# A change to a kernel

A Trainium2 kernel in raw Bass. Each change is traced through the code before it is run; then its result is given, and at the end why.

## The inputs

From the reference program:

~~~python
D_MODEL = 2048
BATCH = 1
SEQ = 512
DEPTH = 1
DEC_BATCH = 8
DEC_SEQ = 8
PAST_LEN = 2048
PAGE_SIZE = 128
D_CONV = D_MODEL // 2
CONV_GROUPS = 8
CONV_W = 31
HEAD_DIM = 128
N_HEADS = (D_MODEL // 2) // HEAD_DIM
N_KV_HEADS = 2
D_ATTN = N_HEADS * HEAD_DIM
D_MIX = D_CONV + D_ATTN
KV_W = N_KV_HEADS * HEAD_DIM
N_IDX_HEADS = 16
IDX_DIM = 64
TOPK_MAX = 256
Q_BLOCK = 128
ROPE_THETA = 10000.0
D_FF = 5632
FFN_CONV_W = 3
EPS = 1e-6
IN_SIZES = [D_CONV, D_CONV, D_ATTN, KV_W, KV_W, N_IDX_HEADS * IDX_DIM, IDX_DIM, N_IDX_HEADS]
IN_SPLITS = [sum(IN_SIZES[:i + 1]) for i in range(len(IN_SIZES) - 1)]
N_IN = sum(IN_SIZES)
kernel_name = 'hymba_conformer_dsa_convffn_step'
_drawn_inputs = setup_inputs
def setup_inputs(seed: int = 0) -> dict:
    key = jax.random.key(seed)
    ks = jax.random.split(key, 32)
    f32 = jnp.float32
    nrm = lambda k, shp, s: jax.random.normal(k, shp, f32) * s
    n_pages = PAST_LEN // PAGE_SIZE
    n_used = DEC_BATCH * n_pages
    n_pool = n_used + max(1, n_used // 4)
    page_table = jax.random.permutation(ks[0], n_pool)[:n_used].reshape(DEC_BATCH, n_pages).astype(jnp.int32)
    D = D_MODEL
    return {
        'x_prompt': nrm(ks[1], (BATCH, SEQ, D), 1.0),
        'x_sample': nrm(ks[2], (DEC_BATCH, DEC_SEQ, D), 1.0),
        'cache_k': nrm(ks[3], (DEPTH, n_pool, PAGE_SIZE, N_KV_HEADS, HEAD_DIM), 1.0),
        'cache_v': nrm(ks[4], (DEPTH, n_pool, PAGE_SIZE, N_KV_HEADS, HEAD_DIM), 1.0),
        'cache_kidx': nrm(ks[5], (DEPTH, n_pool, PAGE_SIZE, IDX_DIM), 1.0),
        'state_conv': nrm(ks[6], (DEPTH, DEC_BATCH, CONV_W - 1, D_CONV), 0.5),
        'state_ffn': nrm(ks[7], (DEPTH, DEC_BATCH, FFN_CONV_W - 1, 2 * D_FF), 1.0),
        'page_table': page_table,
        'c_prompt': nrm(ks[8], (BATCH, D), 1.0),
        'c_sample': nrm(ks[9], (DEC_BATCH, D), 1.0),
        'norm1': 1.0 + nrm(ks[10], (DEPTH, D), 0.02),
        'w_ada': nrm(ks[11], (DEPTH, D, 6 * D), 0.5 * D ** -0.5),
        'b_ada': nrm(ks[12], (DEPTH, 6 * D), 0.02),
        'w_in': nrm(ks[13], (DEPTH, D, N_IN), D ** -0.5),
        'g_q': 1.0 + nrm(ks[14], (DEPTH, HEAD_DIM), 0.02),
        'g_k': 1.0 + nrm(ks[15], (DEPTH, HEAD_DIM), 0.02),
        'w_dw_a': nrm(ks[16], (DEPTH, CONV_W, D_CONV), CONV_W ** -0.5),
        'b_dw_a': nrm(ks[17], (DEPTH, D_CONV), 0.02),
        'gn_g': 1.0 + nrm(ks[18], (DEPTH, D_CONV), 0.02),
        'gn_b': nrm(ks[19], (DEPTH, D_CONV), 0.02),
        'g_o': 1.0 + nrm(ks[20], (DEPTH, HEAD_DIM), 0.02),
        'w_out': nrm(ks[21], (DEPTH, D_MIX, D), D_MIX ** -0.5),
        'norm2': 1.0 + nrm(ks[22], (DEPTH, D), 0.02),
        'w_up': nrm(ks[23], (DEPTH, D, 2 * D_FF), D ** -0.5),
        'w_dw_f': nrm(ks[24], (DEPTH, FFN_CONV_W, 2 * D_FF), FFN_CONV_W ** -0.5),
        'b_dw_f': nrm(ks[25], (DEPTH, 2 * D_FF), 0.02),
        'w_down': nrm(ks[26], (DEPTH, D_FF, D), D_FF ** -0.5),
    }
def setup_inputs(seed=0):
    import zlib
    import numpy as np
    out = dict(_drawn_inputs(seed))
    spreads = {}
    factors = {'g_q': 8.0,
     'g_k': 2.809,
     'b_dw_a': 8.0,
     'gn_g': 38.73,
     'gn_b': 37.044,
     'g_o': 27.162,
     'norm2': 7.809,
     'b_dw_f': 8.0}
    for name, (base, spread) in spreads.items():
        noise = np.random.default_rng([zlib.crc32(name.encode()), seed]).standard_normal(out[name].shape)
        drawn = base * np.exp(spread * noise) if base else spread * noise
        out[name] = __import__('jax').numpy.asarray(drawn.astype(out[name].dtype))
    for name, factor in factors.items():
        out[name] = (out[name] * factor).astype(out[name].dtype)
    return out
~~~

## The kernel

This version passes the check below. Parts that the changes do not touch are left out, as marked.

~~~python
import numpy as np
import concourse.bass as bass
from concourse import mybir
from contextlib import ExitStack
F32 = mybir.dt.float32
F32R = mybir.dt.float32r
BF16 = mybir.dt.bfloat16
I32 = mybir.dt.int32
ACT = mybir.ActivationFunctionType
ALU = mybir.AluOpType
AX = mybir.AxisListType
D, SEQ, DB, DS = 2048, 512, 8, 8
# ... lines 13 to 37 left out
U_IDX = U_ADA + 8 * 8
U_MIX = U_IDX + 9 * 2
U_QKV = U_MIX + 8 * 12
U_ADB = U_QKV + 12 * 2
# ... lines 42 to 44 left out
def const_table():
# ... lines 46 to 53 left out
    def rot(d, n):
        r = np.zeros((n, n), np.float32)
        for m in range(n):
            lo = m % d < d // 2
            r[m + d // 2 if lo else m - d // 2, m] = -1.0 if lo else 1.0
# ... lines 59 to 98 left out
class Tally:
    def __init__(self, base, i=0, per=0):
        self.base, self.i, self.per = base, i, per
        self.whole = ADA1 if base < U_QKV else ADA1 + ADA2 if base < U_ADB else ADA1 + ADA2 + ADA3
        self.whole_per = 8 if U_MIX <= base < U_QKV else 0
    def slot(self, k, n):
        assert self.per % n == 0
        return (self.base + k) % n
    def turn(self, k, n):
        return (self.base + k) // n + self.i * (self.per // n)
    def index(self, k):
        if self.whole_per:
            assert k % 3 == 0
            return self.base - self.whole + k // 3 + self.i * (self.per - self.whole_per)
        return self.base - self.whole + k + self.i * self.per
# ... lines 114 to 134 left out
def layer_program(nc, x_prompt, x_sample, cache_k, cache_v, cache_kidx, state_conv, state_ffn, page_table,
# ... lines 136 to 138 left out
    V, A, G = nc.vector, nc.scalar, nc.gpsimd
    mm, tr = nc.tensor.matmul, nc.tensor.transpose
    ctx = ExitStack()
    with ctx:
# ... lines 143 to 165 left out
        raw = sb("raw", [128, 4, 1024])
        whi = sb("whi", [128, 2, 1024], F32R)
        wlo = sb("wlo", [128, 2, 1024], F32R)
# ... lines 169 to 272 left out
        s_hi, s_lo, s_used, s_au = sem("s_hi"), sem("s_lo"), sem("s_used"), sem("s_au")
# ... lines 274 to 345 left out
        def _(sp):
            def taken(n):
                sp.wait_ge(s_lo, n + 1)
            def multiplied(n):
                sp.wait_ge(s_au, n + 1)
            def weight(u, k, src, width):
                sp.dma_start(raw[:, u.slot(k, 4), :].rearrange("p (k n) -> p k n", n=width), src)\
                    .then_inc(s_raw[u.slot(k, 4)], 16)
            def chunk(u, k, mat, col, width=128, before=None):
                for h in range(2):
                    if before:
                        before(h)
                    else:
                        taken(u.index(k + h) - 4)
                    s = u.slot(k + h, 4)
                    sp.dma_start(raw[:, s, 0:8 * width].rearrange("p (k n) -> p k n", n=width),
# ... lines 362 to 394 left out
            def half(u, k, h, mat, col):
                s = u.slot(k, 4)
                sp.dma_start(raw[:, s, :].rearrange("p (k n) -> p k n", n=128),
# ... lines 398 to 400 left out
            def mix(i):
                u = Tally(U_MIX, i, 12)
                ada_done = lambda m: multiplied(ADA1 + 8 * i + m)
                if i == 0:
                    before = [lambda k=k: taken(u.index(0) - 4 + k) for k in range(4)]
                else:
                    before = [lambda: ada_done(-3), lambda: taken(u.index(0) - 1), lambda: ada_done(-2), lambda: ada_done(-1)]
# ... lines 408 to 418 left out
                taken(u.index(0))
# ... lines 420 to 424 left out
                taken(u.index(3))
# ... lines 426 to 430 left out
                taken(u.index(6))
# ... lines 432 to 447 left out
            u = Tally(U_QKV)
            n = ADA1 + ADA2
            before = [lambda: multiplied(n - 3), lambda: taken(u.index(0) - 1), lambda: multiplied(n - 2), lambda: multiplied(n - 1)]
# ... lines 451 to 463 left out
            for n in range(8):
                ada(Tally(U_ADB + 8 * n), 0, 16 + n, lambda m: taken(Tally(U_OUT).index(m) - 4) if n == 0 and m < 4
                    else multiplied(ADA1 + ADA2 + 8 * n + m - 4))
                if n == 0:
                    sp.wait_ge(s_used, Tally(U_OUT).index(0) + 2)
# ... lines 469 to 475 left out
                src = x_prompt[0, n * 128:n * 128 + 128, :] if n < 4 else x_sample.rearrange("b t d -> (b t) d")
                sp.dma_start(xN2[0:128 if n < 4 else NS, n % 2, :], src).then_inc(s_x2[n % 2], 16)
            for c in range(2):
                chunk(Tally(U_OUT), 2 * c, wout, 128 * c, before=lambda h: multiplied(ADA1 + ADA2 + ADA3 - 4 + 2 * c + h))
            with sp.Fori(1, 8) as i:
                for c in range(2):
                    chunk(Tally(U_OUT, i, 4), 2 * c, wout, i * 256 + 128 * c)
            def up_units(u, k, g, j, rows_of=None):
                for v in range(2):
                    def before(h):
                        taken(u.index(k + 2 * v + h) - 4)
                        if rows_of is not None and h + v == 0:
                            rows_ready(rows_of)
                    chunk(u, k + 2 * v, wup, g * (GT * 128) + (v * DFF + j * 128), before=before)
            def down_unit(u, k, g, m):
                taken(u.index(k) - 4)
                weight(u, k, rows(wdn[bass.ds(g * (GT * 128), GT * 128), m * 256:m * 256 + 256], GT), 256)
            def rows_ready(g):
                sp.wait_ge(s_foe, 3 * g + 4)
            def ffn_out(g, par):
                for v in range(2):
                    cs = bass.ds(g * (GT * 128) + v * DFF, GT * 128)
                    sp.dma_start(nffn_s[0].rearrange("b r c -> (b r) c")[:, cs].rearrange("r (j c) -> j r c", c=128),
                                 foS[64 * v:64 * v + 64, par, :]).then_inc(s_foo[par], 16)
                    sp.dma_start(nffn_p[0, 0, :, cs].rearrange("r (j c) -> j r c", c=128),
                                 foP[8 * v:8 * v + 8, par, :]).then_inc(s_foo[par], 16)
            for h in range(8):
                sp.dma_start(sN[16 * h:16 * h + 16, :], state_ffn[0].rearrange("b r c -> (b r) c")
                             [:, h * SN_T * 128:(h + 1) * SN_T * 128]).then_inc(s_sn, 16)
            for j in range(GT):
                up_units(Tally(U_FFN), 4 * j, 0, j)
            def group(u, g, par):
                up_units(u, 0, g + 1, 0)
                for m in range(8):
                    down_unit(u, 4 + m, g, m)
                up_units(u, 12, g + 1, 1)
                up_units(u, 16, g + 1, 2, rows_of=g)
                ffn_out(g, par)
                up_units(u, 20, g + 1, 3)
            with sp.Fori(0, 5) as r:
                group(Tally(U_FFN + 16, r, 48), 2 * r, 0)
                group(Tally(U_FFN + 40, r, 48), 2 * r + 1, 1)
            for m in range(8):
                down_unit(Tally(U_FFN + 256), m, 10, m)
            rows_ready(10)
            ffn_out(10, 0)
            for n in range(KT):
                sp.wait_ge(s_ye, n + 1)
                cs = slice(n * 128, n * 128 + 128)
                sp.dma_start(y_p[0, :, cs].rearrange("(t p) c -> p t c", p=128),
                             yst[n % 4].rearrange("p (t c) -> p t c", c=128)).then_inc(s_yo[n % 4], 16)
                sp.dma_start(y_s.rearrange("b t d -> (b t) d")[:, cs], yss[:, n % 4, :]).then_inc(s_yo[n % 4], 16)
            sp.wait_ge(s_end, 16)
            sp.wait_ge(s_kio, 32)
            sp.wait_ge(s_ao, 8 * 32)
            sp.wait_ge(s_vo, 4 * 32)
            sp.wait_ge(s_foo[0], 16 + 6 * 64)
            sp.wait_ge(s_foo[1], 16 + 5 * 64)
            for n in range(4):
                sp.wait_ge(s_yo[n], 4 * 32)
        @block.gpsimd
        def _(pool):
            G.memset(ones[:, :], 1.0).then_inc(s_ready, 1)
            G.memset(csT[:, :, NC:], 0.0).then_inc(s_ready, 1)
            def lo(u, k, n, width=1024):
                for m in range(k, k + n):
                    pool.wait_ge(s_hi, u.index(m) + 1)
                    for a in range(0, width, width // 4):
                        last = G.tensor_tensor(wlo[:, u.slot(m, 2), a:a + width // 4], raw[:, u.slot(m, 4), a:a + width // 4],
                                               whi[:, u.slot(m, 2), a:a + width // 4].bitcast(F32), ALU.subtract)
                    last.then_inc(s_lo, 1)
            with pool.Fori(0, 4) as i:
                lo(Tally(U_IDX, i, 4), 0, 4)
            lo(Tally(U_IDX), 16, 2, 640)
            pool.wait_ge(s_pt, 16)
            pool.wait_ge(s_X, KT)
            for n in range(1, 32, 2):
                kid_load(pool, n)
            def conv_rows(i):
                pool.wait_ge(s_ae, i + 1)
# ... lines 556 to 567 stand in the diff
            for b in range(DB):
                w(pool, s_dv, b - 1)
                pages_of(pool, lambda k: Vp[:, b % 2, k, :], cache_v, b, 0, PAGES, s_vp[b % 2])
            with pool.Fori(0, 8) as i:
                lo(Tally(U_OUT, i, 4), 0, 4)
            with pool.Fori(0, 2) as i:
                lo(Tally(U_FFN, i, 8), 0, 8)
            with pool.Fori(0, 31) as i:
                lo(Tally(U_FFN + 16, i, 8), 0, 8)
        @block.scalar
        def _(act):
            act.dma_start(cst[:, :], consts[:, 0:n_small]).then_inc(s_cst, 16)
            a = cols["ident"][0]
            act.dma_start(ident, consts[:, a:a + 128]).then_inc(s_cst, 16)
            a = cols["rep"][0]
            act.dma_start(rep32[:, :], consts[0:NS, a:a + 512]).then_inc(s_cst, 16)
            vec = [(0, norm1[0], 16), (16, norm2[0], 16), (B_DWA, b_dw_a[0], 8), (GN_G, gn_g[0], 8), (GN_B, gn_b[0], 8),
                   (G_Q, g_q[0], 1), (G_K, g_k[0], 1), (G_O, g_o[0], 1)]
            for r, src, n in vec:
                act.dma_start(vN[r:r + n, 0, :], src.rearrange("(r c) -> r c", c=128)).then_inc(s_vec, 16)
            act.dma_start(vN[0:96, 1, :], b_ada[0].rearrange("(r c) -> r c", c=128)).then_inc(s_vec, 16)
            act.dma_start(vN[0:88, 2, :], b_dw_f[0].rearrange("(r c) -> r c", c=128)).then_inc(s_vec, 16)
            wa = w_dw_a[0].rearrange("k (i c) -> (k i) c", c=128)
            act.dma_start(vN[:, 3, :], wa[0:128, :]).then_inc(s_vec, 16)
            act.dma_start(vN[0:120, 4, :], wa[128:248, :]).then_inc(s_vec, 16)
            wf = w_dw_f[0].rearrange("k (i c) -> k i c", c=128)
            for k in range(3):
                act.dma_start(vN[0:88, 5 + k, :], wf[k]).then_inc(s_vec, 16)
            for n in range(5):
                src = x_prompt[0, n * 128:n * 128 + 128, :] if n < 4 else x_sample.rearrange("b t d -> (b t) d")
                act.dma_start(xN[0:128 if n < 4 else NS, n, :], src).then_inc(s_x[n], 16)
            act.dma_start(ptab[:, :], page_table.rearrange("b p -> (b p)").rearrange("(a n) -> a n", a=1))\
                .then_inc(s_pt, 16)
            c0 = cols["cos64"][0]
            act.dma_start(tab[:, :, :], consts[:, c0:c0 + 2 * T].rearrange("p (a t) -> p a t", a=2)).then_inc(s_tab, 16)
            act.wait_ge(s_c, 32)
            A.activation(cN[:, :], cN[:, :], ACT.Silu).then_inc(s_silu, 1)
            def hi(u, k, n=1, width=1024):
                for m in range(k, k + n):
                    act.wait_ge(s_raw[u.slot(m, 4)], (u.turn(m, 4) + 1) * 16)
                    act.wait_ge(s_used, u.index(m) + 1)
                    A.activation(whi[:, u.slot(m, 2), 0:width], raw[:, u.slot(m, 4), 0:width], ACT.Copy)\
                        .then_inc(s_hi, 1)
            def ada_sums(nth, bk=4):
                act.wait_ge(s_au, 8 * nth + 8)
                A.activation(adr[:, :], bank(bk), ACT.Copy).then_inc(s_adr, 1)
            def ada_rows(nb, nth, bk=4):
                ada_sums(nth, bk)
                ada_out(nb, nth, bk)
            def ada_out(nb, nth, bk=4):
                act.wait_ge(s_adt, nth + 1)
                for j in range(4):
                    last = A.activation(adaT[:, bass.ds(nb * 4 + j, 1), :], bank(bk + 1, 128, j * NC, j * NC + NC),
                                        ACT.Identity, bias=vT[:, 1, bass.ds(nb * 4 + j, 1)])
                last.then_inc(s_ade, 1)
            def norm_squares(X):
                for k in range(KT):
                    w(act, s_ssq, k - 1)
                    A.activation(sq[:, k % 2, :], X[:, k, :], ACT.Square).then_inc(s_sq, 1)
                act.wait_ge(s_ssq, KT)
                A.activation(halves(rstd[:, :]), pair(6), ACT.Sqrt, bias=eps[:, 0:1], scale=1.0 / D).then_inc(s_sqr, 1)
            def operand_hi(n0, k0=0, k1=KT):
                for k in range(k0, k1):
                    act.wait_ge(s_ht, n0 * KT + k + 1)
                    A.activation(XH[:, k, :], tmp[:, k % 2, :], ACT.Copy).then_inc(s_hh, 1)
            act.wait_ge(s_vTe, 2)
            ada_rows(4, 0)
            act.wait_ge(s_xe, 17)
            ada_rows(5, 1)
            act.wait_ge(s_xe, 20)
            act.wait_ge(s_ready, 4)
            norm_squares(xT)
            for n in (2, 3):
                ada_rows(4 + n, n)
            for n in range(4):
                ada_rows(n, 4 + n)
                operand_hi(0, 4 * n, 4 * n + 2)
                if n == 3:
                    hi(Tally(U_IDX), 0, 2)
                operand_hi(0, 4 * n + 2, 4 * n + 4)
# ... lines 648 to 689 left out
            def mix(i):
                u = Tally(U_MIX, i, 12)
# ... lines 692 to 704 left out
                act.wait_ge(s_used, u.index(3) + 3)
# ... lines 706 to 709 left out
                if i < 7:
                    hi(Tally(U_MIX, i + 1, 12), 0)
                else:
                    hi(Tally(U_QKV), 0)
                state_in(i)
            hi(Tally(U_MIX), 0)
# ... lines 716 to 723 left out
            u = Tally(U_QKV)
# ... lines 725 to 799 left out
            def up_evac(u, k, g, j, v):
                e = 8 * g + 2 * j + v
                ch = g * GT + (j + v * FT)
                act.wait_ge(s_used, u.index(k) + 3)
# ... lines 804 to 890 left out
        def _(pe):
            pe.sem_inc(s_used, 2)
            def unit(u, m, dst, k0, first, last, width=128, kts=8, k_from=0, nn=0, stride=None, opH=None, opL=None, inc=True,
# ... lines 894 to 896 left out
                for k in range(k_from, kts):
# ... lines 898 to 900 left out
                    h, l = whi[:, s, a:a + width], wlo[:, s, a:a + width]
# ... lines 902 to 911 left out
            def gemm(u, k, slot, rows_=128, operand_from=None, quarter=None, middle=None, last_quarter=None):
                for m in range(2):
                    pe.wait_ge(s_lo, u.index(k + m) + 1)
# ... lines 915 to 928 left out
            def ada_unit(u, k, m, bk=4):
                s = u.slot(k + m, 4)
                pe.wait_ge(s_raw[s], (u.turn(k + m, 4) + 1) * 16)
                for kt in (2 * m, 2 * m + 1):
                    g = 32 * (kt % 4)
                    ins = mm(ps_all[g:g + 32, bk, :], csT[:, kt, :], raw[:, s, kt % 2 * 512:kt % 2 * 512 + 512],
# ... lines 935 to 1087 left out
            def part(u, k, slot, m):
                pe.wait_ge(s_lo, u.index(k) + 1)
# ... lines 1090 to 1101 left out
            def mix(i):
                u = Tally(U_MIX, i, 12)
# ... lines 1104 to 1149 left out
            u = Tally(U_QKV)
# ... lines 1151 to 1340 left out
            def down(u, k, g, par, m, kts=GT, k_from=0):
                gh = lambda kk, t: gH[:, slot_of(par, kk), t * TH:t * TH + TH]
                gl = lambda kk, t: gL[:, slot_of(par, kk), t * TH:t * TH + TH]
                pe.wait_ge(s_lo, u.index(k) + 1)
# ... lines 1345 to 1394 left out
        def _(dve):
            link = Chain(dve, s_dve)
            TT, TS, STT = V.tensor_tensor, V.tensor_scalar, V.scalar_tensor_tensor
# ... lines 1398 to 1429 left out
            def operand(n0, sh, scaled):
                at0 = n0 * 2 * KT
                for k in range(KT + 1):
                    if scaled and k % 4 == 0 and k < KT:
                        dve.wait_ge(s_ade, 5 + k // 4)
                    if k < KT:
                        t = tmp[:, k % 2, :]
                        src = xT[:, k, :] if scaled else x1T[:, k, :]
                        if not scaled:
                            link(TT(t, src, rstd[:, :], ALU.mult))
                            src = t
                        TS(t[:, 0:SEQ], src[:, 0:SEQ], modA[:, k, 0:1], adaT[:, sh + k, 0:1], ALU.mult, ALU.add)
                        link(TT(by8(t[:, SEQ:T]), by8(src[:, SEQ:T]), modA[:, k, 1:].unsqueeze(2).to_broadcast([128, DB, DS]),
                                ALU.mult))
                        TT(by8(t[:, SEQ:T]), by8(t[:, SEQ:T]), adaT[:, sh + k, 1:].unsqueeze(2).to_broadcast([128, DB, DS]),
                           ALU.add).then_inc(s_ht, 1)
                    if k:
                        dve.wait_ge(s_hh, n0 * KT + k)
                        TT(XL[:, k - 1, :], tmp[:, (k - 1) % 2, :], XH[:, k - 1, :].bitcast(F32), ALU.subtract).then_inc(s_X, 1)
# ... lines 1449 to 1452 left out
            for k in range(KT):
                last = TT(xT[:, k, :], xT[:, k, :], rstd[:, :], ALU.mult)
# ... lines 1455 to 1459 left out
            def rope64(slot, v, dst):
                dve.wait_ge(s_rot, v)
                TT(tmp[:, slot, :], tmp[:, slot, :], COS, ALU.mult)
                link(TT(halves(rstd[:, :]), pair(6), halves(SIN), ALU.mult))
                TT(dst, tmp[:, slot, :], rstd[:, :], ALU.add).then_inc(s_rope, 1)
# ... lines 1465 to 1468 left out
            evac(Tally(U_IDX).index(1), 0)
            evac(Tally(U_IDX).index(3), 1)
            with dve.Fori(1, 4) as i:
                link.enter(i, 1, 2)
                for c in range(2):
                    rope64(c, 2 * i + (c - 1), qiT[:, bass.ds(2 * i + (c - 2), 1), :].rearrange("p a t -> p (a t)"))
                    dve.wait_ge(s_rope, 2 * i + (c - 1))
                    evac(Tally(U_IDX, i, 4).index(2 * c + 1), c)
                link.leave(3)
            rope64(0, 7, qiT[:, 6, :])
            dve.wait_ge(s_rope, 7)
            evac(Tally(U_IDX).index(17), 0, 80)
            rope64(1, 8, qiT[:, 7, :])
            dve.wait_ge(s_rope, 8)
            for_sample = lambda q: q[:, :, SEQ:T].rearrange("p c (b t) -> p b c t", t=DS)
            dve.wait_ge(s_qsw, 1)
            by_head = qiD[:, :, :, :].rearrange("p b (c o) t -> p b c o t", o=2)
            for p, o_ in ((0, 0), (64, 1)):
                for b in range(DB):
                    own, sw = qiT[p:p + 64, :, SEQ + 8 * b:SEQ + 8 * b + 8], bank(1).rearrange("p (c n) -> p c n", c=8)
                    V.tensor_copy(by_head[p:p + 64, b, :, o_, :], own)
                    V.tensor_copy(by_head[p:p + 64, b, :, 1 - o_, :], sw[p:p + 64, :, 8 * b:8 * b + 8])
            dve.wait_ge(s_kw, 1)
            V.tensor_copy(wN[:, :, :], bank(2, 128, 0, 64).rearrange("p (n h) -> p n h", h=16))
            V.tensor_copy(m1[:, :], bank(2, 128, 64, 128))
            link(V.memset(W8[:, :, :], 0.0))
            for b in range(DB):
                last = TT(W8[:, b, b * 8:b * 8 + 8], m1[:, b * 8:b * 8 + 8], cc("tmask"), ALU.mult)
            last.then_inc(s_kwv, 1)
            dve.wait_ge(s_rot, 9)
            TT(halves(sq[:, 0, :]), pair(4), halves(COS), ALU.mult)
            link(TT(halves(rstd[:, :]), pair(6), halves(SIN), ALU.mult))
            TT(kiT[:, :], sq[:, 0, :], rstd[:, :], ALU.add).then_inc(s_rope, 1)
            dve.wait_ge(s_kit, 1)
            V.tensor_copy(stage[:, 0:256], bank(3, 128, 0, 256))
            V.tensor_copy(kS[:, 0:64], bank(3, NS, 256, 320)).then_inc(s_kie, 1)
            for n in range(48):
                j, h = n // 16, n % 16
                S = (j + 2) * 128
                dve.wait_ge(s_ir, n + 1)
                wt = wN[:, j + 1, h:h + 1]
                if h == 0:
                    TS(scP[:, j, 0:S], rel[:, n % 2, 0:S], wt, None, ALU.mult).then_inc(s_ia, 1)
                else:
                    STT(scP[:, j, 0:S], rel[:, n % 2, 0:S], wt, scP[:, j, 0:S], ALU.mult, ALU.add).then_inc(s_ia, 1)
                dve.wait_ge(s_ia, n + 1)
            for j in range(3):
                dg = scP[:, j, (j + 1) * 128:(j + 2) * 128]
                last = TT(dg, dg, cc("tri"), ALU.add)
            link(last)
            for t in range(32):
                dve.wait_ge(s_dt, t + 1)
                if t >= 4:
                    dve.wait_ge(s_ds, 2 * t - 6)
                V.tensor_copy(kTb[:, t % 4, :], bank(5, 128, 0, 256)).then_inc(s_de, 1)
            dve.wait_ge(s_da, 40)
            for ch in range(4):
                V.tensor_copy(scD[:, ch * 512:ch * 512 + 512], bank(ch, NS))
            TT(scD[:, PAST:NEW], bank(5, NS, 0, DS), cc("tri8", NS), ALU.add).then_inc(s_scD, 1)
            dve.wait_ge(s_scD, 1)
            def bearer():
                V.memset(dum[:, :], 0.0)
            def take_prompt():
                bearer()
                for j in range(3):
                    last = V.max(out=mx8[:, j, :], in_=scP[:, j, 0:(j + 2) * 128])
                link(last)
                bearer()
                for j in range(3):
                    s = scP[:, j, 0:(j + 2) * 128]
                    last = V.match_replace(out=s, in_to_replace=mx8[:, j, :], in_values=s, imm_value=TAKEN)
                link(last)
            def take_sample():
                bearer()
                link(V.max(out=mx8[0:NS, 3, :], in_=scD[:, :]))
                bearer()
                link(V.match_replace(out=scD[:, :], in_to_replace=mx8[0:NS, 3, :], in_values=scD[:, :], imm_value=TAKEN))
            def inverse(slot, s_root, v):
                dve.wait_ge(s_root, v)
                V.reciprocal(rs[:, slot, 0:5], rs[:, slot, 0:5]).then_inc(s_rq, 1)
            def norm_group(i):
                dve.wait_ge(s_bc, i + 1)
                dve.wait_ge(s_yc, i + 1)
                TT(convT[:, i, 0:SEQ], yc[:, 0:SEQ], bank(6), ALU.mult)
                TT(convT[:, i, SEQ:T], yc[:, SEQ:T], bank(7, 128, 0, NS), ALU.mult).then_inc(s_yn, 1)
# ... lines 1554 to 1561 stand in the diff
                TT(hist[:, 30:30 + TH], bank(2, 128, 0, TH), sg[:, 0:TH], ALU.mult)
                TT(hist[:, 30 + TH:], bank(3, 128, 0, SEQ - TH), sg[:, TH:SEQ], ALU.mult)
                link(TT(yS[:, :], bank(3, 128, SEQ - TH, TH), sg[:, SEQ:T], ALU.mult))
                V.tensor_copy(hs[:, :, CW - 1:], by8(yS[:, :])).then_inc(s_a, 1)
                dve.wait_ge(s_a, i + 1)
                bias = vT[:, 0, i + B_DWA:i + B_DWA + 1]
# ... lines 1568 to 1573 stand in the diff
                    if k == 4:
                        dve.wait_ge(s_ste, i + 1)
                        TT(prod[:, :, :, :], windows(), taps, ALU.mult).then_inc(s_ps, 1)
                    if k == 6:
                        dve.wait_ge(s_ps, 3 * i + 1)
                        V.tensor_reduce(out=own, in_=prod[:, :, :, :].rearrange("p b t k -> p (b t) k"), axis=AX.X, op=ALU.add)\
                            .then_inc(s_ps, 1)
                    if k == 8:
                        dve.wait_ge(s_ps, 3 * i + 2)
# ... lines 1583 to 1588 stand in the diff
                        norm_group(i - 1)
                    if k % 2 == 0:
                        dve.wait_ge(s_pe_, 16 * i + k // 2)
                        STT(even, hist[:, k:k + SEQ], w_tap(i, k), even, ALU.mult, ALU.add).then_inc(s_pe_, 1)
                    else:
                        dve.wait_ge(s_po, 15 * i + k // 2)
                        STT(odd, hist[:, k:k + SEQ], w_tap(i, k), odd, ALU.mult, ALU.add).then_inc(s_po, 1)
                dve.wait_ge(s_pe_, 16 * i + 16)
                dve.wait_ge(s_po, 15 * i + 15)
# ... lines 1598 to 1605 stand in the diff
                slot = m % 2
                dve.wait_ge(s_rot, m + 10)
                dve.wait_ge(s_qq, m + 1)
                link.hold(STT(tmp[:, slot, :], tmp[:, slot, :], v0(G_K if m < 2 else G_Q), COS, ALU.mult, ALU.mult))
                link(TT(halves(rstd[:, :]), pair(6), halves(SIN), ALU.mult))
                link(TT(tmp[:, slot, :], tmp[:, slot, :], rstd[:, :], ALU.add))
            def head(m):
                slot, dst = m % 2, kT[:, m, :] if m < 2 else qT[:, m - 2, :]
                dve.wait_ge(s_bc, 8 + m + 1)
                TT(dst[:, 0:SEQ], tmp[:, slot, 0:SEQ], bank(4), ALU.mult)
                TT(dst[:, SEQ:T], tmp[:, slot, SEQ:T], bank(5, 128, 0, NS), ALU.mult).then_inc(s_rope, 1)
                dve.wait_ge(s_rope, m + 10)
            def rows_out(dst_p, dst_s, n):
                dve.wait_ge(s_vt, n)
                V.tensor_copy(dst_p, bank(6).rearrange("p (n d) -> p n d", d=128))
                V.tensor_copy(dst_s, bank(7, NS, 0, 128)).then_inc(s_ve, 1)
            stage4 = stage[:, :].rearrange("p (n d) -> p n d", d=128)
            u = Tally(U_QKV)
            evac(u.index(3), 1)
            for n in range(3):
                take_prompt()
            take_sample()
            evac(u.index(5), 0, to=vv)
            inverse(0, s_vsq, 8)
            take_prompt()
            take_prompt()
            norm_group(7)
            take_sample()
            for c in range(3, 13):
                if c < 7:
                    take_prompt()
                elif c < 12:
                    take_sample()
                if c == 5:
                    dve.wait_ge(s_kio, 32)
                    dve.wait_ge(s_ao, 256)
                if c == 6:
                    dve.wait_ge(s_vo, 32)
                if c in (5, 6):
                    rows_out(stage4, kS[:, :], c - 4)
                elif c in (7, 8):
                    g = c - 7
                    rows_out(vNat[:, 0:4, g * 128:g * 128 + 128], vNat[0:NS, 4, g * 128:g * 128 + 128], c - 4)
                inverse((c - 3) % 2, s_sqr, c - 1)
                if c < 12:
                    take_sample()
                rope(c - 3)
                head(c - 3)
                if c < 12:
                    evac(u.index(2 * c + 1), c % 2, to=vv if c == 3 else tmp)
            dve.wait_ge(s_used, Tally(U_OUT).index(0) + 2)
            for j in range(3):
                S = (j + 2) * 128
                last = TS(biasP[:, j, 0:S], scP[:, j, 0:S], TAKEN_LIM, BLOCKED, ALU.is_ge, ALU.mult)
            last.then_inc(s_bias, 1)
            dve.wait_ge(s_bias, 1)
            sqf = sq[:, :, :].rearrange("p a b -> p (a b)")[:, 0:1024]
            h8 = lambda ap: ap.rearrange("p (h d) -> p h d", h=8)
            go = v0(G_O)
            def o_norm(blk):
                b0 = 4
                dve.wait_ge(s_pv, 8 * blk + 8)
                w(dve, s_ot, blk)
                l = small[:, 1 + 6 * (blk % 2), :]
                link(V.reciprocal(small[:, 6, :], l))
                o = ps_all[:, b0:b0 + 2, :].rearrange("p a (h d) -> p (a h) d", h=4)
                link(TT(h8(Osb[:, :]), o, small[:, 6, :].unsqueeze(2).to_broadcast([128, 8, 128]), ALU.mult))
                link(TT(sqf, Osb[:, :], Osb[:, :], ALU.mult))
                V.tensor_reduce(out=small[:, 2, :], in_=h8(sqf), axis=AX.X, op=ALU.add).then_inc(s_os, 1)
                dve.wait_ge(s_osq, blk + 1)
                link(V.reciprocal(small[:, 3, :], small[:, 3, :]))
                TT(h8(Osb[:, :]), h8(Osb[:, :]), small[:, 3, :].unsqueeze(2).to_broadcast([128, 8, 128]), ALU.mult)\
                    .then_inc(s_on, 1)
            def o_out(blk):
                b0 = 4
                dve.wait_ge(s_ot, blk + 1)
                o = ps_all[:, b0:b0 + 2, :].rearrange("p a (h d) -> p (a h) d", h=4)
                TS(qT[:, :, blk * 128:blk * 128 + 128], o, go, None, ALU.mult).then_inc(s_oe, 1)
            def take_half(n):
                if n % 2 == 0:
# ... lines 1686 to 1707 left out
            TT(by8(biasD[:, PAST:PADK]), by8(cc("own", NS)), b8[:, :].unsqueeze(1).to_broadcast([NS, 8, 8]), ALU.add)
# ... lines 1709 to 1717 left out
            def d_max(b):
# ... lines 1719 to 1721 left out
                TT(sm(4, 0), sm(4, 1), sm(4, 2), ALU.min).then_inc(s_dm, 1)
# ... lines 1723 to 1725 left out
            for b in range(DB):
# ... lines 1727 to 1738 left out
                link(TT(sm(5, 2), sm(5, l), sm(5, l + 1), ALU.add))
                link(V.reciprocal(sm(5, 2), sm(5, 2)))
                link(TS(Osb[0:NS, 0:128], bank(0, NS, 128, 256), sm(5, 2), None, ALU.mult))
                link(TT(sq[0:NS, 0, 0:128], Osb[0:NS, 0:128], Osb[0:NS, 0:128], ALU.mult))
# ... lines 1743 to 1751 left out
            for k in range(KT):
                src = convT[:, k, :] if k < 8 else qT[:, k - 8, :]
                dve.wait_ge(s_mh, k + 1)
                TT(XL[:, k, :], src, XH[:, k, :].bitcast(F32), ALU.subtract).then_inc(s_X, 1)
# ... lines 1756 to 1759 left out
            def residual(n, slot, gate, done, s_out):
# ... lines 1761 to 1764 left out
                link.hold(TT(by8(yS[:, :]), by8(bank(2 * slot + 1, 128, SEQ - TH, TH)), gs, ALU.mult))
# ... lines 1766 to 1768 left out
                TT(row[:, SEQ:T], row[:, SEQ:T], yS[:, :], ALU.add).then_inc(s_out, 1)
                dve.wait_ge(s_out, done)
            with dve.Fori(0, 8) as i:
                link.enter(i, 0, 2)
                for c in range(2):
                    dve.wait_ge(s_used, Tally(U_OUT, i, 4).index(2 * c + 1) + 3)
# ... lines 1775 to 1799 left out
            def gate(g, j):
                dve.wait_ge(s_gl, 4 * g + j + 1)
                TT(sq[:, 1, :], sq[:, 0, :], tmp[:, 1, :], ALU.mult).then_inc(s_gt, 1)
            def gate_lo(g, j, slot):
                dve.wait_ge(s_gh, 4 * g + j + 1)
                TT(gL[:, slot, :], sq[:, 1, :], gH[:, slot, :].bitcast(F32), ALU.subtract).then_inc(s_g, 1)
# ... lines 1806 to 1810 left out
            def down_out(u, k, g, n):
                if n % 2 == 0:
                    dve.wait_ge(s_dq, 8 * g + (n // 2 + 1))
                else:
                    dve.wait_ge(s_used, u.index(k + n // 2) + 3)
# ... lines 1816 to 1868 left out
~~~

## The check

Each version is built for the chip and then run in the instruction-level simulator with its race detector on. The run must end, and the outputs must be finite and agree with the reference within bounds. A version can fail by a data race, a semaphore race, a deadlock, NaN or inf, wrong values, a read of memory that it has not written, or a refusal by the build. The simulator fills memory that was never written with NaN and refuses most reads of bytes that still belong to an earlier tile.

## Change 1, to the kernel above

~~~diff
--- before.py
+++ after.py
@@ -556,12 +556,7 @@
                 pool.dma_start(nconv_s[0, :, 22:30, i * 128:i * 128 + 128], cvs[:, 0, :]).then_inc(s_ao, 16)
                 pool.dma_start(nconv_p[0, 0, :, i * 128:i * 128 + 128], cvs[0:30, 1, :]).then_inc(s_ao, 16)
             for i in range(8):
-                for k in (0, 3, 6, 9):
-                    lo(Tally(U_MIX, i, 12), k, 1)
-                if i:
-                    conv_rows(i - 1)
-            lo(Tally(U_QKV), 0, 4)
-            conv_rows(7)
+                conv_rows(i)
             with pool.Fori(1, 6) as i:
                 lo(Tally(U_QKV, i, 4), 0, 4)
             pool.wait_ge(s_used, Tally(U_OUT).index(0) + 2)
@@ -1554,8 +1549,13 @@
             def windows():
                 a = hs[:, :, :]
                 return bass.AP(a.tensor, a.offset, [list(a.ap[0]), list(a.ap[1]), [1, DS], [1, CW]])
+            def lo(u, k):
+                dve.wait_ge(s_hi, u.index(k) + 1)
+                TT(wlo[:, u.slot(k, 2), :], raw[:, u.slot(k, 4), :], whi[:, u.slot(k, 2), :].bitcast(F32), ALU.subtract)\
+                    .then_inc(s_lo, 1)
             def mix(i):
                 u = Tally(U_MIX, i, 12)
+                nxt, third = (Tally(U_MIX, i + 1, 12), 3) if i < 7 else (Tally(U_QKV), 1)
                 dve.wait_ge(s_used, u.index(9) + 3)
                 dve.wait_ge(s_sg, i + 1)
                 w(dve, s_at, i)
@@ -1568,6 +1568,7 @@
                 even, odd, own = yb[:, i % 2, 0:SEQ], ye[:, :], yb[:, i % 2, SEQ:T]
                 taps = vT[:, 3:5, :].rearrange("p a (k e) -> p (a k) e", e=8)[:, 0:CW, i]
                 taps = taps.unsqueeze(1).unsqueeze(1).to_broadcast([128, DB, DS, CW])
+                lo(nxt, third)
                 TS(even, hist[:, 0:SEQ], w_tap(i, 0), bias, ALU.mult, ALU.add).then_inc(s_pe_, 1)
                 TS(odd, hist[:, 1:1 + SEQ], w_tap(i, 1), None, ALU.mult).then_inc(s_po, 1)
                 for k in range(2, CW):
@@ -1583,6 +1584,10 @@
                         TS(own, own, bias, None, ALU.add).then_inc(s_ps, 1)
                     if k == 14 and i:
                         inverse(0, s_vsq, i)
+                    if k == 12:
+                        lo(nxt, 2 * third)
+                    if k == 23:
+                        lo(nxt, 3 * third)
                     if k == 22 and i == 7:
                         evac(Tally(U_QKV).index(1), 0)
                     if k == 26 and i:
@@ -1598,8 +1603,15 @@
                 TT(even, even, odd, ALU.add).then_inc(s_y, 1)
                 if i < 7:
                     take_prompt()
+                    if i < 6:
+                        lo(Tally(U_MIX, i + 2, 12), 0)
+                    else:
+                        lo(Tally(U_QKV), 0)
             V.memset(hist[:, 0:CW - 1], 0.0)
             dve.wait_ge(s_tab, 32)
+            for k in (0, 3, 6, 9):
+                lo(Tally(U_MIX), k)
+            lo(Tally(U_MIX, 1, 12), 0)
             for i in range(8):
                 mix(i)
             def rope(m):
~~~

### Trace

1. Hunks in order.
 - Hunk 1 (Pool): removes `lo` for U_MIX k = 0, 3, 6, 9 (i = 0..7) and for U_QKV 0..3. `conv_rows(0..7)` stays. The QKV loop `Fori(1, 6)` stays on Pool.
 - Hunk 2 (DVE): adds `lo(u, k)`, which waits `s_hi`, reads `raw` and `whi`, writes `wlo` and increments `s_lo`. It also adds `nxt, third`.
 - Hunk 3: adds `lo(nxt, third)` before the first taps.
 - Hunk 4: adds `lo(nxt, 2*third)` at k = 12 and `lo(nxt, 3*third)` at k = 23.
 - Hunk 5: adds `lo` of MIX i+2 unit 0, or of QKV unit 0, after `take_prompt`. It also adds five `lo` calls before the mix loop.

2. Coverage.
 - The prologue does MIX0 0, 3, 6, 9 and MIX1 0.
 - mix(0) does MIX1 3, 6, 9 and MIX2 0. mix(3) does MIX4 3, 6, 9 and MIX5 0.
 - mix(5) does MIX6 3, 6, 9 and MIX7 0. mix(6) does MIX7 3, 6, 9 and QKV 0.
 - mix(7) has third = 1 and does QKV 1, 2, 3. Pool continues with QKV 4..23.
 - That is 32 + 4 + 20 units, each once and in index order. No increment is missing.

3. Are index and slot right? `index` with `whole_per` uses k // 3, so k = 0, 3, 6, 9 gives four consecutive indices. For QKV, `index(k)` is plain. `slot(k, 2)` alternates for 0, 3, 6, 9 (parities 0, 1, 0, 1) and for QKV 0..3. `slot(k, 4)` is the expression ACT uses. The DVE and Pool versions name the same bytes.

4. Is the operation legal on DVE? Both inputs and the output are SBUF tensors starting at partition 0. `whi` is read as F32 by bitcast and `wlo` is the F32R tile Pool wrote. `TT(XL..., XH.bitcast(F32), ALU.subtract)` already has this form. The two inputs start in one quadrant, so the hang condition for two SBUF inputs in the Trainium skill's VectorE page does not apply.

5. Is `wlo` free when DVE writes it? ACT's `hi` waits `s_used >= index(m)+1`. PE begins with `sem_inc(s_used, 2)`, so that wait means unit m-2 is consumed. DVE then waits `s_hi >= index+1`, so PE's reads of the same slot are finished. The earlier writer of the slot is ordered through PE too. `raw` is filled before ACT's `s_raw` wait and refilled only after `taken`, a wait on `s_lo`. No printed direct hazard on these buffers appears while the `s_lo` count means what it says.

6. Neighbours on DVE. `lo(nxt, third)` stands after `dve.wait_ge(s_a, i + 1)`. The following `TS(even, hist...)` keeps that wait and does not read `wlo`. At k = 12 and k = 23 the tap waits on `s_pe_` and `s_po` remain. At k = 23 the STT on `odd` still waits `15*i + 11`. The removed Pool block took only its `s_hi` waits with it; `conv_rows` has its own `s_ae` wait.

7. Deadlock at the start of mix(i)? It waits `s_used >= u.index(9)+3`, so all four MIX i units must have their low part. For i = 0 the prologue supplies them; for i = 1 unit 0 comes from the prologue and 3, 6, 9 from mix(0). In the prologue `lo(MIX1, 0)` needs ACT's `hi(Tally(U_MIX, 1, 12), 0)`, printed in ACT's mix(0) before `state_in`. That needs MIX0 units 0, 3, 6 consumed, whose low parts stand earlier on DVE. No printed cycle.

8. Deadlock in a middle trip, i = 3? `lo(MIX4, 3)` needs ACT to be past `state_in(3)` and into its mix(4). `lo(MIX4, 6)` at k = 12 needs MIX4 unit 0 used, and `lo(MIX4, 9)` at k = 23 needs unit 3 used. Both low parts exist by then. At the end, `lo(MIX5, 0)` needs MIX4 unit 6 used. The old k = 4 wait on `s_ste` already forced ACT past `hi(MIX i+1, 0)` early in mix(i), so ACT cannot depend there on the inverse at k = 14. ACT lines 692 to 704 and PE lines 1104 to 1149 are left out, so a cycle through them cannot be excluded or shown.

9. Handover from Pool to DVE. Pool's last IDX unit is 17. Before the prologue DVE ran `evac(Tally(U_IDX).index(17), 0, 80)`, and later waits depend on PE's use of that unit, hence on Pool's `s_lo` increment for it. DVE's first increment therefore follows Pool's last. This handover is ordered.

10. Handover from DVE to Pool, last trip. Does anything make Pool's increment for QKV unit 4 follow DVE's for unit 3? Let B = `index(0)` of QKV. DVE raises `s_lo` to B+2 at the start of mix(7), B+3 at k = 12 and B+4 at k = 23. Pool, after `conv_rows(7)`, waits `s_hi >= B+5`. ACT's hi(4) waits `s_used >= B+5`; with the initial 2 that means units up to 2 are consumed. PE consumes unit 2 after `s_lo >= B+3`. None of these links contains DVE's unit 3.

11. Other possible links. The `raw` refill for unit 4 waits `taken(index(4)-4)`, which is unit 0. `conv_rows(7)` waits `s_ae >= 8`; its producer is not printed. `evac(Tally(U_QKV).index(1), 0)` sits at k = 22, before the k = 23 `lo`, so a consumer of it would not order unit 3 either. A wait on DVE's last `s_y` ahead of hi(4) would order it, but ACT lines 725 to 799 are left out.

12. Consequence along the printed chain. With `s_lo` = B+3, units 0..2 used and DVE between k = 12 and k = 23, ACT can make hi(4) and Pool can add one, giving B+4. In `gemm`, PE's `pe.wait_ge(s_lo, u.index(k + m) + 1)` for unit 3 wants B+4. Either Pool's or DVE's increment can meet it, and PE may then read `wlo` slot 3 % 2 before DVE writes unit 3. Formerly Pool's single order excluded this. The `s_hi` and `s_used` waits allow a run-ahead of two units, which is exactly enough.

13. Weighing. Counts, slots, legality and the first handover close. A cycle through unseen lines is a lesser possibility. The printed chain leaves the second handover open: two engines increment `s_lo` and a wait can be met by the wrong one. The stale `wlo` read would follow from that same wait. The forecast is a semaphore race at QKV unit 3, with real doubt because an unprinted ACT wait could order it.

Verdict before the run: it fails with a semaphore race (chance of passing: 42 in 100).

### Result

The version failed with a semaphore race.

~~~text
SemaphoreRace: Pool (I-4999) increments semaphore 115:s_lo from 54 to 55 and is not ordered after SP (I-1404)'s wait for it >= 54, which can be met by DVE (I-31368) (incremented it to 54) and also by this update: on hardware the wait may pass after either.
~~~

## Trying a fix

Step 10 found this handover. With `index(0)` of QKV at 50, DVE's update to 54 is unit 3, Pool's to 55 unit 4; SP's wait is likely `taken` on unit 3. Pool must wait for 54 before its QKV loop, its only takeover from DVE.

~~~diff
--- before.py
+++ after.py
@@ -558,4 +558,5 @@
             for i in range(8):
                 conv_rows(i)
+            pool.wait_ge(s_lo, Tally(U_QKV).index(3) + 1)
             with pool.Fori(1, 6) as i:
                 lo(Tally(U_QKV, i, 4), 0, 4)
~~~

Every Pool update from 55 on then follows DVE's update to 54, and so all the updates that any wait for 54 or less counts. The wait names a count that only DVE supplies, and Pool's own later increments cannot meet it. The message shows DVE already reaching 54, so a cycle through the new wait is unlikely. Another ordering that the moved work removed in unprinted lines is the remaining risk, a small one. Chance of passing: 88 in 100.

The patched version passed the check.

The pass confirms that one wait for DVE's last increment orders Pool's QKV updates behind it; the patched version was not run on a chip. It cures the fault and keeps the moved low parts on DVE. It gives up Pool's chance to subtract for QKV unit 4 before DVE has done unit 3. What SP's wait guards was inferred from left-out QKV calls, and the run does not settle it.

## Why change 1 failed

The rule, from the message: an increment that a wait did not count must be ordered after that wait or after the increments it counted, or it may meet the wait in their place. Before the change, Pool's own sequence of `lo` calls kept units 3 and 4 in that order.

On a chip the early order (not run) would let SP overwrite `raw` that DVE still reads, and let PE read `wlo` unwritten for unit 3. The printed waits do not prevent it; left-out ACT lines might delay it.

The trace in hindsight. The forecast was right. Steps 10 and 12 decided it: the units-up-to-2 bound, and two engines able to bring `s_lo` to B+4. Step 12 followed PE's wait; the message names SP's wait for the same value, which the trace did not follow. Step 8's use of `s_ste` rested on an unprinted producer, and step 9's handover on the left-out body of `evac`. Step 11's doubt is settled by the race report: no left-out ACT wait supplied the order. The pass of the patched version also settles, for the simulator, the cycle feared in step 8 and the handover in step 9.

To carry over. When part of a run of increments on one counting semaphore moves to another engine, check at each handover that the new engine's first increment is ordered after the old engine's last, or else after each wait that counts on the old engine's increments; a consumer chain that lags by two units does not prove it.
